# A change to a kernel

A Trainium2 kernel in raw Bass. Each change is traced through the code before it is run; then its result is given, and at the end why.

## The inputs

From the reference program:

~~~python
D_MODEL = 2048
BATCH = 1
SEQ = 256
DEPTH = 1
HEAD_DIM = 128
N_HEADS = 4
BRANCH_WIDTH = N_HEADS * HEAD_DIM
N_BRANCHES = 4
DIFF_DIM = HEAD_DIM // 2
IDX_HEADS = 16
IDX_DIM = 64
TOPK_MAX = 256
DILATED_CONFIGS = ((128, 1), (512, 4), (2048, 16))
N_BUCKETS = 32
MAX_DISTANCE = 2048
BLOCK_Q = 128
RMS_EPS = 1e-6
N_BIAS_HEADS = 3 * N_HEADS
QKV_COLS = 3 * BRANCH_WIDTH
IN_SIZES = (N_BRANCHES * BRANCH_WIDTH, N_BRANCHES * D_MODEL, QKV_COLS, IDX_HEADS * IDX_DIM,
            IDX_DIM, IDX_HEADS, QKV_COLS, N_HEADS, QKV_COLS, QKV_COLS)
IN_OFFSETS = tuple(int(o) for o in np.cumsum(IN_SIZES)[:-1])
N_IN = int(sum(IN_SIZES))
MIX_WIDTH = D_MODEL
GROUP_WIDTH = MIX_WIDTH // 4
N_HEADS_PER_MIXER = GROUP_WIDTH // HEAD_DIM
CHUNK = 128
SHORT_CONV = 3
CONFORMER_CONV = 31
POOL_WINDOWS = (2, 4, 8, 16)
POOL_GROUP = GROUP_WIDTH // len(POOL_WINDOWS)
D_FF = ((8 * D_MODEL // 3 + 255) // 256) * 256
PLE_DIM = 256
EPS = 1e-6
A_COLS = 2 * GROUP_WIDTH
def setup_inputs(seed=0):
    out = dict(first_inputs(seed))
    for name, value in second_inputs(seed + 1).items():
        if name != "x":
            out[name + "_2"] = value
    return out
def setup_inputs(seed=0):
    import zlib
    import numpy as np
    out = dict(_drawn_inputs(seed))
    spreads = {}
    factors = {'diff_lk1': 5.892,
     'diff_lq2': 6.225,
     'diff_subln_w': 3.534,
     'sgu_ln_g_2': 6.134,
     'sgu_ln_b_2': 33.152,
     'sgu_b_2': 4.474,
     'cf_conv_b_2': 5.005,
     'cf_ln_g_2': 3.726,
     'cf_ln_b_2': 8.0,
     'norm_ple_g_2': 34.9,
     'pool_scale_2': 3.158,
     'norm_ffn_g_2': 3.449}
    for name, (base, spread) in spreads.items():
        noise = np.random.default_rng([zlib.crc32(name.encode()), seed]).standard_normal(out[name].shape)
        drawn = base * np.exp(spread * noise) if base else spread * noise
        out[name] = jnp.asarray(drawn.astype(out[name].dtype))
    for name, factor in factors.items():
        out[name] = (out[name] * factor).astype(out[name].dtype)
    return out
~~~

## The kernel

This version passes the check below. Parts that the changes do not touch are left out, as marked.

~~~python
from contextlib import ExitStack
import numpy as np
import concourse.bass as bass
from concourse import mybir
F32 = mybir.dt.float32
F32R = mybir.dt.float32r
I32 = mybir.dt.int32
ACT = mybir.ActivationFunctionType
ALU = mybir.AluOpType
AX = mybir.AxisListType
NEG = -1.0e30
TAKEN = -3.0e38
# ... lines 13 to 28 left out
def flat(ap):
    return ap.rearrange("p a b -> p (a b)")
# ... lines 31 to 34 left out
        self.number, self.name, self.kind, self.W, self.cols, self.parts = number, name, kind, W, cols, parts
        self.first, self.last = first, first + len(parts) - 1
# ... lines 37 to 39 left out
        self.freed = self.crossed = 0
# ... lines 41 to 52 left out
def plan(A):
# ... lines 54 to 109 left out
    def down(js, turn):
# ... lines 111 to 139 left out
    freed, crossed = {True: 0, False: 0}, 0
    for g in groups:
        freed[g.by_act] += g.kind != "S"
        g.freed = freed[g.by_act]
# ... lines 144 to 149 left out
def fills(units):
    def first(name):
# ... lines 152 to 169 left out
        after, slot = free.pop(0)
# ... lines 171 to 194 left out
def build_hybrid(nc, A, C, out, scratch):
    with ExitStack() as ctx:
        def sem(name):
            return ctx.enter_context(nc.semaphore(name))
        def sb(name, shape, dt=F32, where=None):
            return (where or ctx).enter_context(nc.sbuf_tensor(name, shape, dt))
        hi = [sb(f"hi{i}", [128, UNIT], F32R) for i in range(H)]
        raw, lo = [], []
        for i in range(R):
# ... lines 204 to 209 stand in the diff
        for b in range(4):
            with ExitStack() as here:
                sb(f"below raw in Y{b}", [128, b * UNIT], F32, here) if b else None
                in_raw = sb(f"raw in Y{b}", [128, UNIT], F32, here)
            with ExitStack() as here:
                sb(f"below lo in Y{b}", [128, b * UNIT], F32, here) if b else None
# ... lines 216 to 221 stand in the diff
        VC = sb("VC", [128, 93])
# ... lines 223 to 225 left out
        sb("to 64 bytes", [128, 19])
# ... lines 227 to 237 left out
        with ExitStack() as p1:
# ... lines 239 to 242 left out
            YN = sb("YN", [128, 2, 512], F32, p1)
# ... lines 244 to 253 left out
        with ExitStack() as p1:
            GSFH = sb("GSFH", [128, 4, 4, 128], F32R, p1)
            GSFL = sb("GSFL", [128, 4, 4, 128], F32R, p1)
            GCG = sb("GCG", [128, 1024], F32, p1)
# ... lines 258 to 270 left out
        M, THG = [M0[:, :], M1[:, :], M2[:, :], M3[:, :]], [THG0[:, :], THG1[:, :]]
        with ExitStack() as p2:
            sb("below X", [128, 8192], F32, p2)
            X = sb("X", [128, 2, 2048], F32, p2)
            FW = sb("FW", [128, 2048], F32, p2)
        with ExitStack() as p3:
# ... lines 277 to 280 left out
            B = sb("B", [128, 4, 1024], F32, p3)
# ... lines 282 to 285 left out
            SW = sb("SW", [128, 4, 128], F32, p3)
# ... lines 287 to 290 left out
        with ExitStack() as p4:
            S1B = sb("S1B", [128, 512], F32, p4)
            SU3 = sb("SU3", [128, 512], F32, p4)
            CG = sb("CG", [128, 1024], F32, p4)
            THF = sb("THF", [128, 1024], F32, p4)
            HB = sb("HB", [128, 2, 512], F32, p4)
# ... lines 297 to 301 left out
            PP = sb("PP", [128, 2, 256], F32, p4)
# ... lines 303 to 323 left out
        psB = ctx.enter_context(nc.psum_tensor("psB", [128, 2, 1024], F32))
# ... lines 325 to 333 left out
        SUB, lam, pr, s2 = small(1), small(1), small(2), small(2)
# ... lines 335 to 345 left out
        hi_made, lo_made, unit_done = sem("hi_made"), sem("lo_made"), sem("unit_done")
# ... lines 347 to 349 left out
        bank_act, bank_dve, crossed = sem("bank_act"), sem("bank_dve"), sem("crossed")
# ... lines 351 to 367 left out
        flip_turned, flip_high, flip_low = sem("flip_turned"), sem("flip_high"), sem("flip_low")
        branch_added, fw_landed = sem("branch_added"), sem("fw_landed")
        xr_landed = [sem(f"xr_landed{i}") for i in range(4)]
        ss1_made, h_made, ss2_made, ss3_made, ss4_made, ss5_made = [sem(n) for n in (
# ... lines 372 to 378 stand in the diff
        gelu_sq, gelu_in, gelu_th = sem("gelu_sq"), sem("gelu_in"), sem("gelu_th")
# ... lines 380 to 382 left out
        mix_high, mix_low, short_taps = sem("mix_high"), sem("mix_low"), sem("short_taps")
# ... lines 384 to 390 stand in the diff
        half_done, r5_made, scaled_act, scaled_dve, out_stored = [sem(n) for n in (
# ... lines 392 to 402 left out
        def block_of(j):
            return j % 2
        def turned(n):
            return n + 1 - sum(m < n for m in MOVES)
# ... lines 407 to 417 stand in the diff
            return g.name[1] + (GATES if g.name[0] == "S" else 0)
        def copied(g, n):
            return sum_copied, 4 * order(g) + {"P1": 1, "P5": 2, "U2": 3, "U3": 4}[n]
        def opened(m, n):
            return gate_made, 2 * m + {"t1": 1, "t0": 2}[n]
# ... lines 423 to 428 left out
        def up(j, n):
            return up_made, GATES + 3 * j + {"t0": 1, "t1": 2, "hidden": 3}[n]
# ... lines 431 to 434 left out
        def done(name):
            return named[name].last + 1
        def bank(g):
            return psA[:, g.pair, :] if g.pair < 2 else psB[:, 0, :]
        def quarter(g, name):
            n = g.banks[name]
            c = slice(512 * (n % 2), 512 * (n % 2) + 512)
# ... lines 442 to 445 left out
        def halves(g):
            name, n = g.name
# ... lines 448 to 454 stand in the diff
        ATTEND = {s + i: (b, i) for b, s, n in ((0, 32, 6), (1, 43, 6), (2, 59, 11), (3, 75, 6)) for i in range(n)}
        OUT, MIXERS, OUT2 = [named[n].first for n in (("out", 0), ("cf", 0), ("out2", 0))]
        EARLY = (MIXERS + 26, MIXERS + 29, MIXERS + 30)
        ATTENDED = {38: 0, 49: 1, 72: 2, 81: 3}
# ... lines 459 to 474 stand in the diff
        TAPS = [(j, c) for j in range(31) for c in range(2)]
# ... lines 476 to 494 left out
        def cols(f):
            return X[:, :, 512 * f:512 * f + 512]
        def scale_cols(gcol, f):
            return [VC[:, gcol + 4 * f + k:gcol + 4 * f + k + 1] for k in range(4)]
        outv = out[0].rearrange("(t p) n -> p t n", p=128)
        xv = A["x"][0].rearrange("(t p) n -> p t n", p=128)
        def sync_program(e):
# ... lines 502 to 510 left out
            for n in loads[2:]:
# ... lines 512 to 515 left out
                if after:
                    e.wait_ge(unit_done, after)
# ... lines 518 to 521 left out
            for t in range(2):
                for f in (3, 2):
                    fs = slice(512 * f, 512 * f + 512)
                    e.wait_ge(scaled_dve, 2 * t + 4 - f)
# ... lines 526 to 538 stand in the diff
                             (VR[64:68, :], vec("cf_conv_b_2")), (VR[68:72, :], vec("cf_ln_g_2")),
                             (VR[72:76, :], vec("cf_ln_b_2")), (VR[76:80, :], vec("pool_scale_2")),
# ... lines 541 to 544 left out
                e.dma_start(dst, src).then_inc(vr_landed, 16)
            e.wait_ge(rb_filled, 1)
            e.dma_start(RB[0:32, :], A["rel_bias"]).then_inc(rb_landed, 16)
            for dst, src in ((OH[0:33, :, :], C["c_oh"]), (CM[:, :], C["c_cm"]), (FB, rows(A["fox_b_f"], 4)),
                             (LQ[:, 0:64], rows(A["diff_lq1"], 64)), (LQ[:, 64:128], rows(A["diff_lk1"], 64)),
                             (LQ[:, 128:192], rows(A["diff_lq2"], 64)), (LQ[:, 192:256], rows(A["diff_lk2"], 64))):
                e.dma_start(dst, src).then_inc(oh_landed, 16)
# ... lines 552 to 554 left out
            e.dma_start(scratch[8:12, :], G[0:4, 1, :]).then_inc(bias_out, 16)
# ... lines 556 to 577 stand in the diff
            def three(dst, A2, B2, first, last):
                e.matmul(dst, A2[0], B2[0], start=first, stop=False, skip_group_check=True)
                e.matmul(dst, A2[0], B2[1], start=False, stop=False, skip_group_check=True)
                return e.matmul(dst, A2[1], B2[0], start=False, stop=last, skip_group_check=True)
            def operand(name, kb):
                if name in ("branch", "out", "out2", "down"):
                    return YH[kb // 4][:, kb % 4, :], YL[kb // 4][:, kb % 4, :]
# ... lines 585 to 587 left out
            def await_operand(g, i):
# ... lines 589 to 593 left out
                elif name == "branch":
                    e.wait_ge(flip_low, n // 4 + 1)
                elif name == "out":
                    e.wait_ge(flip_low, MERGED + i + 1)
                elif name in ("cf", "v2", "u2", "zd", "scc", "sch", "bg"):
                    e.wait_ge(flip_low, FIRST + i + 1)
                elif name == "out2":
                    e.wait_ge(mix_low, i + 1)
                elif name == "down":
                    e.wait_ge(flip_low, HIDDEN + n // 4 + i + 1)
                elif name == "proj":
                    e.wait_ge(pt_made, 1)
                else:
                    e.wait_ge(flip_low, THIRD + i + 1)
# ... lines 608 to 694 left out
            def mixed(u):
# ... lines 696 to 701 left out
                t0, t1 = slice(0, 128), slice(128, 256)
# ... lines 703 to 754 left out
            def unit(u):
# ... lines 756 to 780 left out
                for j, (_, kb) in enumerate(part):
                    first = i == 0 and j == 0
# ... lines 783 to 887 left out
            def attend(b, i):
                h = value_of(b, i)
                if h is not None:
                    n, hs = HEAD0[b] + h, slice(128 * h, 128 * h + 128)
                    src, v = h % 2, V2[:, b % 2]
# ... lines 893 to 905 left out
                if turn:
                    h, src = turn
# ... lines 908 to 950 left out
            def merge(f):
                src = M[f].rearrange("p (t n) -> p t n", t=2)
# ... lines 953 to 955 left out
            def turn_h(n, f):
                e.wait_ge(flip_low, n)
                flip(lambda t, k: X[:, t, 512 * f + 128 * k:512 * f + 128 * k + 128], 1)
            def spatial():
                ps, z2 = c4(psB[:, 1, :]), B[:, 0, :].rearrange("p (t n) -> p t n", t=2)
                e.wait_ge(sgu_v_made, 1)
                e.wait_ge(sw_made, 1)
                e.wait_ge(flip_low, FIRST + 4)
# ... lines 964 to 972 left out
            def side(u):
# ... lines 974 to 995 left out
                    attended(3)
# ... lines 997 to 1014 stand in the diff
                    channel_sum(psB[:, 0, 0:256], CA, channels_summed)
# ... lines 1016 to 1022 stand in the diff
                    x.then_inc(pool_dotted, 1)
                if u == MIXERS + 28:
                    e.wait_ge(cv_squared, 1)
                    channel_sum(psB[:, 0, 512:768], CB, channels_summed)
# ... lines 1027 to 1040 stand in the diff
                    e.wait_ge(flip_low, HIDDEN + j)
                    flip(lambda t, k: HB[:, t, 128 * k:128 * k + 128], 1)
                if u in TURN3:
                    e.wait_ge(bank_dve, freed(("down", LAST_DOWN + TURN3[u])))
                    e.wait_ge(pt_made, 1)
                    turn_h(THIRD + TURN3[u], TURN3[u])
# ... lines 1047 to 1052 left out
            e.transpose(psB[:, 1, 1008:1024], VN[:, :], ID[0:16, 0:16]).then_inc(nw_turned, 1)
# ... lines 1054 to 1062 left out
        def scalar_program(e):
            steps = [0]
            def finish(x):
                steps[0] += 1
                x.then_inc(act_step, 1)
                e.wait_ge(act_step, steps[0])
            def split(u):
# ... lines 1070 to 1076 left out
                if u >= H:
                    e.wait_ge(unit_done, u - H + 1)
                e.activation(hi[u % H][:, 0:m], raw[slot][:, 0:m], ACT.Copy).then_inc(hi_made, 1)
            def first_split(u, ks):
                for k in ks:
                    s = slice(512 * k, 512 * k + 512)
                    e.wait_ge(first_landed[u][k], 16)
                    e.activation(hi[u][:, s], raw[u][:, s], ACT.Copy).then_inc(first_high if k < 3 else hi_made, 1)
            def high(n, dst, pair, scale):
                ps = c4(psB[:, pair, :])
                e.wait_ge(flip_turned, turned(n))
                if isinstance(scale, float):
                    e.activation(dst, ps, ACT.Copy, scale=scale).then_inc(flip_high, 1)
                else:
                    for k in range(4):
# ... lines 1092 to 1099 stand in the diff
                    e.wait_ge(made, f)
                finish(e.activation(JK, src[:, 0, fs], ACT.Square, accum_out=dst[:, f:f + 1]))
                e.activation(JK, src[:, 1, fs], ACT.Square, accum_out=dst[:, 4 + f:5 + f]).then_inc(made, 1)
# ... lines 1103 to 1110 left out
            def turn_x(f, ks=range(4)):
                for k in ks:
# ... lines 1113 to 1115 left out
                    e.activation(XH[:, c, :], quads[f][:, k, :], ACT.Copy, scale=NW[:, c:c + 1]).then_inc(xh_made, 1)
            def attend(b, i, u):
                h = value_of(b, i)
                if h is not None and b == 2:
                    hs = slice(128 * h, 128 * h + 128)
                    e.wait_ge(values_dotted, HEAD0[b] + h + 1)
                    if h == 0:
                        e.wait_ge(flip_low, 2)
# ... lines 1124 to 1130 left out
                if turn:
# ... lines 1132 to 1136 left out
                    e.activation(PS[:, h % 2, :], PT, ACT.Copy).then_inc(probs_copied, 1)
# ... lines 1138 to 1167 left out
            def side(u):
# ... lines 1169 to 1178 left out
                if u == 6:
                    e.wait_ge(vec_turned, 1)
                    e.activation(VC[:, :], psB[:, 1, 0:93], ACT.Copy)
                    e.activation(CW[:, :], psB[:, 1, 512:636], ACT.Copy, scale=0.5).then_inc(vec_made, 1)
                    e.wait_ge(rx_spread, 1)
                    e.activation(RX[:, :], psB[:, 0, 0:256], ACT.Copy).then_inc(rx_copied, 1)
                if u == 7:
                    e.wait_ge(bias_dotted, 1)
                    e.activation(G[0:8, 0, :], psB[0:8, 0, 0:384], ACT.Copy)
                    e.activation(G[0:4, 1, :], psB[0:4, 0, 512:896], ACT.Copy).then_inc(bias_made, 1)
                if u == 12:
# ... lines 1190 to 1193 left out
                    e.activation(WI2[:, 1, :], SPREAD[:, 1, 0:16], ACT.Copy, scale=rw[:, 1:2]).then_inc(wi_made, 1)
# ... lines 1195 to 1207 left out
                if u == 26:
                    e.wait_ge(cum_dotted, 1)
                    e.activation(cq, OB[:, 0:8], ACT.Copy).then_inc(cq_made, 1)
                if u in ATTEND:
                    attend(*ATTEND[u], u)
                if u in MOVEDA:
# ... lines 1214 to 1225 stand in the diff
                if u == MIXERS + 2:
                    e.wait_ge(sb_dotted, 1)
                    e.activation(SB[:, :], psB[:, 0, 0:256], ACT.Copy).then_inc(sb_made, 1)
                if u in (MIXERS + 6, MIXERS + 15):
                    h = (u - MIXERS - 6) // 9
                    cs = slice(2 * h, 2 * h + 2)
                    e.wait_ge(bank_dve, freed(("cf", h)))
# ... lines 1233 to 1239 stand in the diff
                if u in (MIXERS + 15, MIXERS + 16):
# ... lines 1241 to 1259 left out
                if u == MIXERS + 26:
                    e.wait_ge(channels_summed, 1)
                    e.activation(ST[:, 0, :], psB[:, 0, 0:256], ACT.Copy, scale=1.0 / 512).then_inc(cm_made, 1)
# ... lines 1263 to 1278 left out
                if u in TURN2:
                    f = TURN2[u]
# ... lines 1281 to 1287 stand in the diff
                if u in TURN3:
                    f = TURN3[u]
                    high(THIRD + f, XH[:, 4 * f:4 * f + 4, :], 1, scale_cols(48, f))
            def mixed(u):
# ... lines 1292 to 1294 left out
                first, third, gates_sum = (GS1B, GSU3, GCG) if early else (S1B, SU3, CG)
                if role == "a":
                    e.wait_ge(unit_done, u + 1)
# ... lines 1298 to 1301 left out
                    elif j:
                        e.wait_ge(*up(j - 1, "hidden"))
                    else:
                        e.wait_ge(sf_low, 2)
                    e.activation(first[:, :], quarter(g, "A"), ACT.Copy).then_inc(sum_copied, 1)
                elif role == "x":
                    e.wait_ge(unit_done, u + 1)
                    if j and early:
                        e.wait_ge(*gates(j - 1, "N2"))
                    elif j:
                        e.wait_ge(*up(j - 1, "hidden"))
                    e.activation(gates_sum[:, 512:1024], quarter(g, "C"), ACT.Copy).then_inc(sum_copied, 1)
                elif role == "f":
                    e.wait_ge(unit_done, u + 1)
                    e.activation(gates_sum[:, 0:512], quarter(g, "A"), ACT.Copy).then_inc(sum_copied, 1)
                elif role == "e":
                    e.wait_ge(unit_done, u + 1)
                    if j and early:
                        e.wait_ge(*opened(j - 1, "t1"))
                    e.activation(third[:, :], quarter(g, "A"), ACT.Copy).then_inc(sum_copied, 1)
                elif role == "p0" and early:
# ... lines 1323 to 1326 left out
                    e.wait_ge(*opened(j, "t1"))
# ... lines 1328 to 1477 left out
        def vector_program(e):
            steps = [0]
            def finish(x):
                steps[0] += 1
                x.then_inc(dve_step, 1)
                e.wait_ge(dve_step, steps[0])
# ... lines 1484 to 1514 left out
            def mixed(u):
# ... lines 1516 to 1521 left out
                def form(dst, p, q):
# ... lines 1523 to 1525 left out
                    e.tensor_tensor(of[dst], of[p], of[q], ALU.subtract).then_inc(form_made, 1)
# ... lines 1527 to 1541 left out
            def gate_up(u):
# ... lines 1543 to 1546 left out
                if role == "d":
                    e.wait_ge(*copied(g, "U3"))
                    finish(e.tensor_tensor(sums1, sums1, third[:, :], ALU.add))
                    e.wait_ge(unit_done, g.first + STEPS.index("p3") + 1)
                    e.tensor_tensor(sums1, sums1, quarter(g, "D"), ALU.add).then_inc(gate_made, 1)
                elif role == "p0":
                    e.wait_ge(unit_done, g.first + STEPS.index("d") + 1)
# ... lines 1554 to 1559 left out
            def ended(g):
                name, j = g.name
                e.wait_ge(unit_done, g.last + 1)
                e.wait_ge(*copied(g, "P1"))
                if name == "gs":
                    e.tensor_tensor(GS1B[:, :], GS1B[:, :], quarter(g, "B"), ALU.add).then_inc(up_made, 1)
# ... lines 1566 to 1577 stand in the diff
                finish(e.tensor_tensor(T[:, :, :], XH[:, 0:8, :].bitcast(F32), XL[:, 0:8, :].bitcast(F32), ALU.add))
                e.tensor_tensor(S3, A11, A21, ALU.subtract)
                finish(e.tensor_tensor(S1, A21, A22, ALU.add))
                finish(e.tensor_tensor(S2, S1, A11, ALU.subtract))
                e.tensor_tensor(S4, A12, S2, ALU.subtract).then_inc(sf_sum, 1)
            def forms_low(n):
                F, FH, FL = (GSS, GSFH, GSFL) if n == 1 else (SS, SFH, SFL)
                e.wait_ge(sf_high, n)
                e.tensor_tensor(FL[:, :, :, :], F[:, :, :, :], FH[:, :, :, :].bitcast(F32), ALU.subtract).then_inc(sf_low, 1)
            def low(n, dst, dstH, pair, scale):
                ps, dH = c4(psB[:, pair, :]), dstH.bitcast(F32)
                e.wait_ge(flip_high, n + 1)
                if isinstance(scale, float):
                    e.scalar_tensor_tensor(out=dst, in0=ps, scalar=scale, in1=dH, op0=ALU.mult,
                                           op1=ALU.subtract).then_inc(flip_low, 1)
                else:
                    for k in range(4):
# ... lines 1595 to 1606 stand in the diff
                for q in range(4):
                    x = e.scalar_tensor_tensor(out=to[:, :, q, :], in0=m[:, :, q, :], scalar=scale, in1=h[:, :, q, :],
                                               op0=ALU.mult, op1=ALU.subtract)
                x.then_inc(flip_low, 1)
# ... lines 1611 to 1625 left out
            def first_split(u, ks):
                for k in ks:
# ... lines 1628 to 1632 left out
                    e.tensor_tensor(lo[u][:, s], raw[u][:, s], hi[u][:, s].bitcast(F32),
                                    ALU.subtract).then_inc(first_low if k < 3 else lo_made, 1)
# ... lines 1635 to 1815 left out
            def side(u):
# ... lines 1817 to 1824 left out
                if u == 6:
                    e.wait_ge(vec_made, 1)
                    e.tensor_scalar(SUB, VC[:, 80:81], 0.4, None, ALU.mult).then_inc(sub_made, 1)
# ... lines 1828 to 1846 left out
                if u == 25:
                    finish(e.tensor_scalar(SC[:, :], SC[:, :], -2.0e38, NEG, ALU.is_gt, ALU.mult))
                    e.wait_ge(softlog_made, 1)
                    e.scalar_tensor_tensor(out=ls, in0=FF, scalar=0.0, in1=ex, op0=ALU.min, op1=ALU.subtract).then_inc(ls_made, 1)
# ... lines 1851 to 1859 left out
                if u in ATTENDED and ATTENDED[u] < 3:
                    b = ATTENDED[u]
                    if b == 2:
                        e.wait_ge(diff_scaled, 1)
# ... lines 1864 to 1875 stand in the diff
                    f = MERGE[u]
                    low(MERGED + f, YL[f], YH[f], 1, 0.5)
                if u == MIXERS:
# ... lines 1879 to 1890 stand in the diff
                if u in CONV:
# ... lines 1892 to 1898 left out
                if u == MIXERS + 15:
                    gelu_end(B[:, 0, :], B[:, 1, :], 1)
                    finish(e.tensor_reduce(gm, B[:, 0, :].rearrange("p (g d) -> p g d", g=8), AX.X, ALU.add))
                    e.tensor_scalar(gm, gm, -1.0 / 128, None, ALU.mult).then_inc(sgu_stats, 1)
                if u == MIXERS + 17:
# ... lines 1904 to 1906 left out
                    finish(e.tensor_scalar(gy, gy, 0.5, None, ALU.mult))
# ... lines 1908 to 1914 stand in the diff
                    gelu_poly(B[:, 3, :], B[:, 2, :], 2)
# ... lines 1916 to 1920 left out
                if u == MIXERS + 26:
                    e.wait_ge(cm_made, 1)
                    e.tensor_tensor(CA[:, :, :], CA[:, :, :], over(ST[:, 0, :], 4), ALU.subtract).then_inc(ca_centered, 1)
                if u == MIXERS + 28:
# ... lines 1925 to 1930 left out
                    e.wait_ge(sb_made, 1)
# ... lines 1932 to 1956 left out
                if u in TURN2:
                    f = TURN2[u]
                    low(SECOND + f, XL[:, 4 * f:4 * f + 4, :], XH[:, 4 * f:4 * f + 4, :], 1, scale_cols(32, f))
                if u == BEGIN[0] + 3:
                    e.wait_ge(ss3_made, 4)
                    row_sums(ss3, v2)
                    mean_eps(v2, 2048)
# ... lines 1964 to 1973 stand in the diff
                if u in TURN3:
                    f = TURN3[u]
                    low(THIRD + f, XL[:, 4 * f:4 * f + 4, :], XH[:, 4 * f:4 * f + 4, :], 1, scale_cols(48, f))
# ... lines 1977 to 1982 left out
            def post(g):
# ... lines 1984 to 1998 left out
                elif name == "branch":
                    b, f = n // 4, n % 4
                    e.wait_ge(unit_done, g.last + 1)
                    if b == 0:
                        e.wait_ge(bank_act, freed(("gate", f)))
                        if f == 0:
                            e.wait_ge(flip_low, 3)
                        else:
                            e.wait_ge(flip_turned, turned(3))
# ... lines 2008 to 2017 left out
                elif name == "out":
                    e.wait_ge(unit_done, g.last + 1)
                    e.wait_ge(xr_landed[n], 16)
                    e.tensor_tensor(cols(n), cols(n), ps.rearrange("p (t n) -> p t n", t=2), ALU.add).then_inc(bank_dve, 1)
# ... lines 2022 to 2027 stand in the diff
                    e.wait_ge(sb_made, 1)
                    e.tensor_tensor(CA[:, cs, :], c4(ps)[:, 0:2, :], over(SB[:, :], 2), ALU.mult)
                    e.tensor_tensor(CB[:, cs, :], c4(ps)[:, 2:4, :], over(SB[:, :], 2), ALU.mult).then_inc(bank_dve, 1)
                elif name == "u2":
                    e.wait_ge(unit_done, g.last + 1)
                    e.tensor_tensor(c4(B[:, 3, :]), c4(ps), over(SB[:, :], 4), ALU.mult).then_inc(bank_dve, 1)
                elif name == "zd":
                    e.memset(PA[:, :, 0:16], 0.0)
                    e.wait_ge(unit_done, g.last + 1)
                    e.tensor_tensor(PA[:, :, 16:272], c4(ps), over(SB[:, :], 4), ALU.mult).then_inc(bank_dve, 1)
                elif name == "scc":
# ... lines 2039 to 2045 stand in the diff
                elif name == "sch":
                    e.memset(SCt[:, :, 0:2], 0.0)
                    e.wait_ge(unit_done, g.last + 1)
                    e.wait_ge(bank_act, freed(("scc", 0)))
                    e.tensor_tensor(SCt[:, :, 2:258], c4(ps), c4(B[:, 0, :]), ALU.mult).then_inc(bank_dve, 1)
                elif name == "bg":
                    t = c4(B[:, 3, :])
                    e.wait_ge(unit_done, g.last + 1)
                    e.tensor_tensor(t, c4(ps), c4(B[:, 2, :]), ALU.mult).then_inc(bank_dve, 1)
                    part_low(t, 1, 1.0, 4)
                elif name == "out2":
                    e.wait_ge(unit_done, g.last + 1)
                    for t in range(2):
                        c = slice(512 * n, 512 * n + 512)
# ... lines 2060 to 2070 stand in the diff
                        th = THF[:, 512 * t:512 * t + 512]
# ... lines 2072 to 2076 left out
                        e.scalar_tensor_tensor(out=X[:, t, fs], in0=th, scalar=0.5, in1=X[:, t, fs], op0=ALU.mult,
# ... lines 2078 to 2089 left out
            for u in range(n_units):
# ... lines 2091 to 2099 left out
                if u == GATE_SUMS:
                    e.wait_ge(flip_turned, turned(3))
                    input_forms(GXT, GSS)
                if u == SUMS:
                    e.wait_ge(flip_low, SECOND + 2)
# ... lines 2105 to 2192 left out
~~~

## The check

Each version is built for the chip and then run in the instruction-level simulator with its race detector on. The run must end, and the outputs must be finite and agree with the reference within bounds. A version can fail by a data race, a semaphore race, a deadlock, NaN or inf, wrong values, a read of memory that it has not written, or a refusal by the build. The simulator fills memory that was never written with NaN and refuses most reads of bytes that still belong to an earlier tile. The race detector takes semaphore waits and drains, with what follows from them, as order. Queue order serves between TensorE's matmuls and transposes, except in the row-tile case below; on another engine it does not order a compute instruction's write after an earlier compute instruction's read, whatever the distance. It also counts as data races, when nothing orders them, two engines on one PSUM bank and 32-partition quadrant, reads included; two matmuls from different row tiles of one tiling mode into one bank and quadrant; and two Pool instructions in which different Q7 cores both read or both write the same 16 partitions, the cores being counted from each operand's start partition. A wait on an engine's compute instruction covers its earlier compute instructions. Most reads of SBUF or PSUM bytes last written under another tensor's name are refused, padding included.

## Change 1, to the kernel above

~~~diff
--- before.py
+++ after.py
@@ -204,6 +204,8 @@
             with ExitStack() as here:
                 raw.append(sb(f"raw{i}", [128, UNIT], F32, here))
             lo.append(sb(f"lo{i}", [128, UNIT], F32R))
+        with ExitStack() as here:
+            in_X = sb("squares in X", [128, 4, 2, 1024], F32, here)
         XHL = sb("XHL", [128, 16, 2, 256], F32R)
         XH, XL = XHL[:, :, 0, :], XHL[:, :, 1, :]
         blocks = []
@@ -216,6 +218,7 @@
                 blocks.append((in_raw, sb(f"lo in Y{b}", [128, UNIT], F32R, here)))
         YHL = sb("YHL", [128, 4, 2, 4, 256], F32R)
         YH, YL = [[YHL[:, b, n, :, :] for b in range(4)] for n in range(2)]
+        PT2 = blocks[3][0][:, 512:1024].rearrange("p (k t) -> p k t", k=2)
         PH, PL = YHL[:, 3, 0, 0:2, :], YHL[:, 3, 1, 0:2, :]
         ID = sb("ID", [128, 128])
         TR = sb("TR", [128, 256])
@@ -372,7 +375,7 @@
             "ss1_made", "h_made", "ss2_made", "ss3_made", "ss4_made", "ss5_made")]
         srd_made, sb_dotted, sb_made = sem("srd_made"), sem("sb_dotted"), sem("sb_made")
         mixers_landed = sem("mixers_landed")
-        sw_turned, sw_made = sem("sw_turned"), sem("sw_made")
+        sw_made = sem("sw_made")
         conv_tanh, conv_taps, channels_summed, cm_made, ca_centered, cv_squared = [sem(n) for n in (
             "conv_tanh", "conv_taps", "channels_summed", "cm_made", "ca_centered", "cv_squared")]
         ca_normed, cn_made = sem("ca_normed"), sem("cn_made")
@@ -384,7 +387,7 @@
         ffn_scales, p_landed, p_turned, ph_made, pt_made = [sem(n) for n in (
             "ffn_scales", "p_landed", "p_turned", "ph_made", "pt_made")]
         form_made, sf_sum, sf_high, sf_low = [sem(n) for n in ("form_made", "sf_sum", "sf_high", "sf_low")]
-        squares_turned, squares_moved = sem("squares_turned"), sem("squares_moved")
+        squares_turned, squares_moved = sem("squares_turned"), [sem(f"squares_moved{i}") for i in range(2)]
         sum_copied, gate_made, up_made, gates_ready = [sem(n) for n in ("sum_copied", "gate_made", "up_made", "gates_ready")]
         fg_tanh, ple_scale, ple_tanh, ple_sum, fg_landed = [sem(n) for n in (
             "fg_tanh", "ple_scale", "ple_tanh", "ple_sum", "fg_landed")]
@@ -407,11 +410,16 @@
         def squared(n):
             return 2 * MOVES.index(n) + 2
         def landed_square(n):
-            return 256 * (MOVES.index(n) + 1)
+            i = MOVES.index(n)
+            return squares_moved[i % 2], 256 * (i // 2 + 1)
+        def by_squares(x):
+            return x.rearrange("p (r k t c) -> p r k t c", r=4, k=4, t=2)
         def turning(b):
-            return blocks[b][0][:, 1024:2048].rearrange("p (r k t c) -> p r k t c", r=4, k=4, t=2)
+            return by_squares(blocks[b][0][:, 1024:2048])
+        def spare(f):
+            return in_X[:, (3, 2, 3)[f], :, :]
         def moved(x):
-            return flat(x).rearrange("p (q m c) -> p m q c", q=4, m=8)
+            return x.rearrange("p (q m c) -> p m q c", q=4, m=8)
         def ordered(x):
             return x.rearrange("p k (t q c) -> p (k t) q c", t=2, q=4)
         def order(g):
@@ -448,7 +456,7 @@
             dst, n = (QI, n + 1) if name == "qi" else ({"q": QT, "k": KT}[name], n % 2)
             return dst[:, 2 * n:2 * n + 2, :]
         MERGED, FIRST, SECOND, HIDDEN, THIRD = 4, 8, 12, 16, 27
-        MOVES = (0, 1, 2)
+        MOVES = (0, 1, 2, FIRST, FIRST + 1, FIRST + 2, SECOND, SECOND + 1, SECOND + 2) + tuple(HIDDEN + j for j in range(10)) + (THIRD, THIRD + 1)
         HEADS = {13 + 2 * n: range(4 * n, 4 * n + 4) for n in range(4)}
         TOPK = {21 + n: (2 * n, 2 * n + 1) for n in range(4)}
         FORGET = {27 + h: h for h in range(4)}
@@ -459,16 +467,19 @@
         MOVEDA = {42: 0, 53: 1, 76: 2}
         LAST_GATES = named["gs", GATES - 1].first
         MERGE = {LAST_GATES + 3: 0, LAST_GATES + 5: 1, OUT: 2, OUT + 1: 3}
-        TURN1 = {OUT + 6 + 4 * f: f for f in range(4)}
-        TURN2 = {OUT2 + 6 + 4 * f: f for f in range(4)}
+        TURN1 = {OUT + 18: 3}
+        TURN2 = {OUT2 + 18: 3}
         BEGIN = [named["S", j].first for j in range(11)]
         LAST_DOWN = 4 * LAST_TURN
-        TURN3 = {named["down", LAST_DOWN + f].last + 2: f for f in range(4)}
-        TURNH = {named["down", 4 * j - 4].first + 1: j for j in range(1, 11)}
-        TURNH[BEGIN[1] + 3] = 0
+        TURN3 = {named["down", LAST_DOWN + f].last + 6 - f: f for f in (2, 3)}
+        MOVEDX = {OUT + 8 + 4 * f: (FIRST, f, 16) for f in range(3)}
+        MOVEDX.update({OUT2 + 8 + 4 * f: (SECOND, f, 32) for f in range(3)})
+        MOVEDX.update({named["down", LAST_DOWN + f].last + 5: (THIRD, f, 48) for f in range(2)})
+        TURNH = {named["down", LAST_DOWN].first + 1: 10}
+        MOVEDH = {BEGIN[j + 1] + 8: j for j in range(10)}
         ENDED = {g.last + 1: g for g in groups if g.kind == "S"}
         GATE_SUMS = named["gate", 2].first
-        SUMS = OUT2 + 10
+        SUMS = OUT2 + 12
         FORMS_LOW = {GATE_SUMS + 1: 1, SUMS + 1: 2}
         P_TURN = named["down", LAST_DOWN].first + 3
         PLE = named["ple", 0].first
@@ -526,13 +537,15 @@
                     e.dma_start(outv[:, t, fs], PJ[:, t, fs]).then_inc(out_stored, 16)
             e.wait_ge(out_stored, 8 * 16)
         def gpsimd_program(e):
-            def move(n, b, dst):
-                squares, to = turning(b), flat(dst[:, :, :]).rearrange("p (q n) -> p q n", q=4)
+            def move(n, squares, dst):
+                to = dst.rearrange("p (q n) -> p q n", q=4)
                 e.wait_ge(squares_turned, squared(n))
                 for q in range(4):
                     for r in range(4):
                         e.dma_start(to[32 * r:32 * r + 32, q, :],
-                                    squares[32 * q:32 * q + 32, r, :, :, :]).then_inc(squares_moved, 16)
+                                    squares[32 * q:32 * q + 32, r, :, :, :]).then_inc(landed_square(n)[0], 16)
+            def move_x(first, f):
+                move(first + f, by_squares(spare(f)[:, 0, :]), spare(f)[:, 1, :])
             e.wait_ge(unit_done, 1)
             for dst, src in ((VR[0:16, :], vec("norm_w")), (VR[16:32, :], vec("norm_mix_g_2")),
                              (VR[32:48, :], vec("norm_ffn_g_2")), (VR[48:64, :], vec("norm_ple_g_2")),
@@ -556,22 +569,36 @@
             e.wait_ge(bias_out, 32)
             e.dma_start(BT[:, :, :], bass.AP(scratch.tensor, scratch.offset, [[1, 128], [384, 12], [1, 256]])).then_inc(bt_landed, 16)
             for b in range(3):
-                move(b, b, YN)
+                move(b, turning(b), flat(YN[:, :, :]))
             e.wait_ge(flip_turned, turned(MERGED + 3))
             for f in range(4):
                 e.dma_start(cols(f), xv[:, :, 512 * f:512 * f + 512]).then_inc(xr_landed[f], 16)
                 if f == 0:
                     e.dma_start(FW[:, :], rows(A["final_norm_w"], 2048)).then_inc(fw_landed, 16)
+            for f in range(3):
+                move_x(FIRST, f)
             e.wait_ge(unit_done, done(("out", 3)))
             e.wait_ge(srd_made, 1)
             e.dma_start(LG[:, 0, :], rows(A["sgu_ln_g_2"], 512)).then_inc(mixers_landed, 16)
             e.dma_start(LG[:, 1, :], rows(A["sgu_ln_b_2"], 512)).then_inc(mixers_landed, 16)
             e.dma_start(BS[:, :], rows(A["sgu_b_2"], 512)).then_inc(mixers_landed, 16)
             e.dma_start(PW[:, :, :], A["pool_w_2"][0].rearrange("g c d -> c g d")).then_inc(mixers_landed, 16)
-            e.dma_start(B[:, 1, 0:512].rearrange("p (h s) -> p h s", h=4),
-                        A["sgu_w_2"][0].rearrange("h t s -> t h s")).then_inc(mixers_landed, 16)
+            for r in range(4):
+                e.dma_start(B[32 * r:32 * r + 32, 1, 0:512].rearrange("p (m c) -> p m c", m=16),
+                            A["sgu_w_2"][0][:, :, 32 * r:32 * r + 32].rearrange("h (q i) s -> i (h q) s", i=32)
+                            ).then_inc(mixers_landed, 16)
+            for f in range(3):
+                move_x(SECOND, f)
             e.wait_ge(unit_done, done(("out2", 3)))
-            e.dma_start(PP[:, :, :], A["p_2"][0, 0].rearrange("(t p) c -> p t c", p=128)).then_inc(p_landed, 16)
+            for r in range(4):
+                for k in range(2):
+                    c = 128 * k + 32 * r
+                    e.dma_start(PP[32 * r:32 * r + 32, k, :].rearrange("p (m c) -> p m c", m=8),
+                                A["p_2"][0, 0][:, c:c + 32].rearrange("(m i) c -> i m c", i=32)).then_inc(p_landed, 16)
+            for j in range(10):
+                move(HIDDEN + j, turning(block_of(j)), flat(HB[:, :, :]))
+            for f in range(2):
+                move_x(THIRD, f)
             e.wait_ge(unit_done, done(("down", LAST_DOWN + 3)))
             e.dma_start(FG[:, :], rows(A["final_norm_g_2"], 2048)).then_inc(fg_landed, 16)
         def tensor_program(e):
@@ -997,18 +1024,12 @@
                 if u in MERGE:
                     merge(MERGE[u])
                 if u in TURN1:
-                    e.wait_ge(h_made, TURN1[u] + 1)
+                    e.wait_ge(h_made, 4)
                     turn_h(FIRST + TURN1[u], TURN1[u])
                 if u == MIXERS + 2:
                     e.wait_ge(srd_made, 1)
                     e.wait_ge(ss2_made, 4)
                     e.matmul(psB[:, 0, 0:256], ONE, ST[:, 0, :], start=True, stop=True).then_inc(sb_dotted, 1)
-                if u == MIXERS + 5:
-                    e.wait_ge(mixers_landed, 5 * 16)
-                    e.wait_ge(sb_made, 1)
-                    for h in range(4):
-                        x = e.transpose(psB[:, 0, 128 * h:128 * h + 128], B[:, 1, 128 * h:128 * h + 128], ID[:, :])
-                    x.then_inc(sw_turned, 1)
                 if u == MIXERS + 26:
                     e.wait_ge(conv_taps, 124)
                     e.wait_ge(sw_made, 1)
@@ -1016,7 +1037,7 @@
                 if u == MIXERS + 28:
                     ps, w4 = c4(psB[:, 1, :]), c4(B[:, 3, :])
                     e.wait_ge(pool_ready, 1)
-                    e.wait_ge(mixers_landed, 5 * 16)
+                    e.wait_ge(mixers_landed, 8 * 16)
                     e.wait_ge(sgu_made, 1)
                     for g in range(4):
                         x = e.matmul(ps[:, g, :], PW[:, g, :], w4[:, g, :], start=True, stop=True)
@@ -1027,14 +1048,6 @@
                 if u in TURN2:
                     e.wait_ge(bank_dve, freed(("out2", TURN2[u])))
                     turn_h(SECOND + TURN2[u], TURN2[u])
-                if u == P_TURN:
-                    ps = psB[:, 1, 0:512].rearrange("p (k t) -> p k t", k=2)
-                    e.wait_ge(p_landed, 16)
-                    e.wait_ge(flip_low, HIDDEN + 11)
-                    for k in range(2):
-                        for t in range(2):
-                            x = e.transpose(ps[:, k, 128 * t:128 * t + 128], PP[:, t, 128 * k:128 * k + 128], ID[:, :])
-                    x.then_inc(p_turned, 1)
                 if u in TURNH:
                     j = TURNH[u]
                     e.wait_ge(*up(j, "hidden"))
@@ -1092,8 +1105,15 @@
                         x = e.activation(dst[:, k, :], ps[:, k, :], ACT.Copy, scale=scale[k])
                     x.then_inc(flip_high, 1)
             def high_moved(n, dst, src, scale):
-                e.wait_ge(squares_moved, landed_square(n))
-                e.activation(ordered(dst), moved(src[:, :, :]), ACT.Copy, scale=scale).then_inc(flip_high, 1)
+                e.wait_ge(*landed_square(n))
+                if isinstance(scale, list):
+                    for k in range(4):
+                        x = e.activation(dst[:, k, :].rearrange("p (t q c) -> p t q c", t=2, q=4),
+                                         src.rearrange("p (q k t c) -> p k t q c", q=4, k=4, t=2)[:, k, :, :, :],
+                                         ACT.Copy, scale=scale[k])
+                    x.then_inc(flip_high, 1)
+                    return
+                e.activation(ordered(dst), moved(src), ACT.Copy, scale=scale).then_inc(flip_high, 1)
             def squares(f, src, dst, made):
                 fs = slice(512 * f, 512 * f + 512)
                 if f:
@@ -1214,12 +1234,15 @@
                     b = MOVEDA[u]
                     if b == 2:
                         e.wait_ge(sub_made, 1)
-                    high_moved(b, YH[b], YN, SUB if b == 2 else 0.5)
+                    high_moved(b, YH[b], flat(YN[:, :, :]), SUB if b == 2 else 0.5)
                 if u in ATTENDED and ATTENDED[u] == 3:
                     high(3, YH[3], 0, 0.5)
                 if u in MERGE:
                     f = MERGE[u]
                     high(MERGED + f, YH[f], 1, 0.5)
+                if u in MOVEDX:
+                    first, f, g = MOVEDX[u]
+                    high_moved(first + f, XH[:, 4 * f:4 * f + 4, :], spare(f)[:, 1, :], scale_cols(g, f))
                 if u in TURN1:
                     f = TURN1[u]
                     high(FIRST + f, XH[:, 4 * f:4 * f + 4, :], 1, scale_cols(16, f))
@@ -1233,7 +1256,7 @@
                     e.activation(CB[:, cs, :], CB[:, cs, :], ACT.Tanh, scale=0.5).then_inc(conv_tanh, 1)
                 if u == MIXERS + 12:
                     e.wait_ge(bank_act, freed(("v2", 0)))
-                    e.wait_ge(sw_turned, 1)
+                    e.wait_ge(sw_made, 1)
                     gelu_inner(B[:, 0, :], B[:, 1, :])
                 if u == MIXERS + 14:
                     gelu_outer(B[:, 1, :], 1)
@@ -1281,7 +1304,10 @@
                     high(SECOND + f, XH[:, 4 * f:4 * f + 4, :], 1, scale_cols(32, f))
                 if u == P_TURN:
                     e.wait_ge(p_turned, 1)
-                    e.activation(PH, psB[:, 1, 0:512].rearrange("p (k t) -> p k t", k=2), ACT.Copy).then_inc(ph_made, 1)
+                    e.activation(PH, PT2, ACT.Copy).then_inc(ph_made, 1)
+                if u in MOVEDH:
+                    j = MOVEDH[u]
+                    high_moved(HIDDEN + j, YH[block_of(j)], flat(HB[:, :, :]), 1.0)
                 if u in TURNH:
                     j = TURNH[u]
                     high(HIDDEN + j, YH[block_of(j)], 1, 1.0)
@@ -1566,12 +1592,16 @@
                     return
                 e.tensor_tensor(S1B[:, :], S1B[:, :], quarter(g, "B"), ALU.add).then_inc(up_made, 1)
                 e.wait_ge(*gate(j, "gated"))
-                e.wait_ge(flip_turned, turned(HIDDEN + j - 1))
                 e.scalar_tensor_tensor(out=HB[:, 1, :], in0=quarter(g, "A"), scalar=r2h[:, 1:2], in1=CG2, op0=ALU.mult,
                                        op1=ALU.mult).then_inc(up_made, 1)
                 e.wait_ge(*up(j, "t0"))
                 e.scalar_tensor_tensor(out=HB[:, 0, :], in0=S1B[:, :], scalar=r2h[:, 0:1], in1=CG1, op0=ALU.mult,
                                        op1=ALU.mult).then_inc(up_made, 1)
+                if j < 10:
+                    e.wait_ge(*up(j, "t1"))
+                    turn_squares(HB, turning(block_of(j)), 1)
+                    e.wait_ge(*up(j, "hidden"))
+                    turn_squares(HB, turning(block_of(j)), 0)
             def input_forms(T, F):
                 A11, A12, A21, A22 = [T[:, k:k + 4, t:t + 128] for t in (0, 128) for k in (0, 4)]
                 S1, S2, S3, S4 = [F[:, n, :, :] for n in range(4)]
@@ -1595,12 +1625,24 @@
                         x = e.scalar_tensor_tensor(out=dst[:, k, :], in0=ps[:, k, :], scalar=scale[k], in1=dH[:, k, :],
                                                    op0=ALU.mult, op1=ALU.subtract)
                     x.then_inc(flip_low, 1)
-            def turn_squares(src, b, t):
-                e.transpose(turning(b)[:, :, :, t, :].rearrange("p r k c -> p k r c"),
+            def turn_squares(src, to, t):
+                e.transpose(to[:, :, :, t, :].rearrange("p r k c -> p k r c"),
                             src[:, t, :].rearrange("p (k r c) -> p k r c", k=4, r=4)).then_inc(squares_turned, 1)
+            def turn_x_squares(f):
+                for t in range(2):
+                    turn_squares(cols(f), by_squares(spare(f)[:, 0, :]), t)
             def low_moved(n, dst, dstH, src, scale):
-                to, m, h = ordered(dst), moved(src[:, :, :]), ordered(dstH).bitcast(F32)
                 e.wait_ge(flip_high, n + 1)
+                if isinstance(scale, list):
+                    to, h = [x.rearrange("p k (t q c) -> p k t q c", t=2, q=4) for x in (dst, dstH.bitcast(F32))]
+                    m = src.rearrange("p (q k t c) -> p k t q c", q=4, k=4, t=2)
+                    for k in range(4):
+                        for t in range(2):
+                            x = e.scalar_tensor_tensor(out=to[:, k, t, :, :], in0=m[:, k, t, :, :], scalar=scale[k],
+                                                       in1=h[:, k, t, :, :], op0=ALU.mult, op1=ALU.subtract)
+                    x.then_inc(flip_low, 1)
+                    return
+                to, m, h = ordered(dst), moved(src), ordered(dstH).bitcast(F32)
                 if scale is None:
                     e.tensor_tensor(to, m, h, ALU.subtract).then_inc(flip_low, 1)
                     return
@@ -1864,12 +1906,12 @@
                     else:
                         e.wait_ge(heads_read, heads_before(b, 4))
                     for t in range(2):
-                        turn_squares(YN, b, t)
+                        turn_squares(YN, turning(b), t)
                 if u in MOVEDA:
                     b = MOVEDA[u]
                     if b == 2:
                         e.wait_ge(sub_made, 1)
-                    low_moved(b, YL[b], YH[b], YN, SUB if b == 2 else 0.5)
+                    low_moved(b, YL[b], YH[b], flat(YN[:, :, :]), SUB if b == 2 else 0.5)
                 if u in ATTENDED and ATTENDED[u] == 3:
                     low(3, YL[3], YH[3], 0, 0.5)
                 if u in MERGE:
@@ -1879,12 +1921,17 @@
                     mix_scales()
                 if u == MIXERS + 2:
                     e.memset(HP[:, :, 0:30], 0.0)
+                if u in MOVEDX:
+                    first, f, g = MOVEDX[u]
+                    kb = slice(4 * f, 4 * f + 4)
+                    low_moved(first + f, XL[:, kb, :], XH[:, kb, :], spare(f)[:, 1, :], scale_cols(g, f))
                 if u in TURN1:
                     f = TURN1[u]
                     low(FIRST + f, XL[:, 4 * f:4 * f + 4, :], XH[:, 4 * f:4 * f + 4, :], 1, scale_cols(16, f))
                 if u == MIXERS + 5:
-                    e.wait_ge(sw_turned, 1)
-                    e.tensor_tensor(SW[:, :, :], psB[:, 0, 0:512].rearrange("p (h s) -> p h s", h=4),
+                    e.wait_ge(mixers_landed, 8 * 16)
+                    finish(e.transpose(B[:, 1, 512:1024], B[:, 1, 0:512]))
+                    e.tensor_tensor(SW[:, :, :], B[:, 1, 512:1024].rearrange("p (h s) -> p h s", h=4),
                                     over(TR[:, 0:128], 4), ALU.mult).then_inc(sw_made, 1)
                 if u == MIXERS + 6:
                     conv_start(0)
@@ -1908,7 +1955,7 @@
                     e.tensor_tensor(gm, gm, gy, ALU.mult).then_inc(sgu_stats, 1)
                 if u == MIXERS + 20:
                     e.wait_ge(sgu_applied, 2)
-                    e.wait_ge(mixers_landed, 5 * 16)
+                    e.wait_ge(mixers_landed, 8 * 16)
                     finish(e.tensor_tensor(z2, z2, over(LG[:, 0, :], 2), ALU.mult))
                     e.tensor_tensor(z2, z2, over(LG[:, 1, :], 2), ALU.add).then_inc(sgu_v_made, 1)
                 if u == MIXERS + 22:
@@ -1964,10 +2011,16 @@
                     rsqrt(v2, rr_, w2_)
                     finish(e.tensor_scalar(hr2, rr_, 0.5, None, ALU.mult))
                     e.tensor_tensor(r2h, hr2, rr_, ALU.mult).then_inc(ffn_scales, 1)
+                if u == P_TURN - 1:
+                    e.wait_ge(p_landed, 8 * 16)
+                    e.wait_ge(unit_done, done(("S", 10)))
+                    e.transpose(flat(PT2), flat(PP[:, :, :])).then_inc(p_turned, 1)
                 if u == P_TURN:
                     e.wait_ge(ph_made, 1)
-                    e.tensor_tensor(PL, psB[:, 1, 0:512].rearrange("p (k t) -> p k t", k=2), PH.bitcast(F32),
-                                    ALU.subtract).then_inc(pt_made, 1)
+                    e.tensor_tensor(PL, PT2, PH.bitcast(F32), ALU.subtract).then_inc(pt_made, 1)
+                if u in MOVEDH:
+                    j = MOVEDH[u]
+                    low_moved(HIDDEN + j, YL[block_of(j)], YH[block_of(j)], flat(HB[:, :, :]), None)
                 if u in TURNH:
                     j = TURNH[u]
                     low(HIDDEN + j, YL[block_of(j)], YH[block_of(j)], 1, 1.0)
@@ -2022,6 +2075,9 @@
                     e.wait_ge(ss1_made, n + 1)
                     e.wait_ge(fw_landed, 16)
                     e.tensor_tensor(cols(n), cols(n), over(FW[:, 512 * n:512 * n + 512], 2), ALU.mult).then_inc(h_made, 1)
+                    if n < 3:
+                        e.wait_ge(h_made, n + 1)
+                        turn_x_squares(n)
                 elif name == "cf":
                     cs = slice(2 * n, 2 * n + 2)
                     e.wait_ge(unit_done, g.last + 1)
@@ -2039,7 +2095,7 @@
                     gelu_end(B[:, 3, :], B[:, 2, :], 2)
                     ps, t4 = [x.rearrange("p (h t s) -> p h t s", h=4, t=2) for x in (psB[:, 1, :], B[:, 2, :])]
                     e.wait_ge(spatial_dotted, 1)
-                    e.wait_ge(mixers_landed, 5 * 16)
+                    e.wait_ge(mixers_landed, 8 * 16)
                     e.tensor_tensor(t4[:, :, 0, :], ps[:, :, 0, :], c4(BS[:, :]), ALU.add)
                     finish(e.tensor_tensor(t4[:, :, 1, :], ps[:, :, 1, :], c4(BS[:, :]), ALU.add))
                     e.tensor_tensor(B[:, 3, :], B[:, 3, :], B[:, 2, :], ALU.mult).then_inc(sgu_made, 1)
@@ -2060,11 +2116,17 @@
                         x = e.scalar_tensor_tensor(out=X[:, t, c], in0=X[:, t, c], scalar=r1[:, t:t + 1],
                                                    in1=ps[:, 512 * t:512 * t + 512], op0=ALU.mult, op1=ALU.add)
                     x.then_inc(bank_dve, 1)
+                    if n < 3:
+                        e.wait_ge(bank_dve, g.freed)
+                        turn_x_squares(n)
                 elif name == "down":
                     f = n % 4
                     e.wait_ge(unit_done, g.last + 1)
                     e.wait_ge(bank_dve, g.freed - 1)
                     e.tensor_tensor(cols(f), cols(f), ps.rearrange("p (t n) -> p t n", t=2), ALU.add).then_inc(bank_dve, 1)
+                    if n in (LAST_DOWN, LAST_DOWN + 1):
+                        e.wait_ge(bank_dve, g.freed)
+                        turn_x_squares(f)
                 elif name == "ple" and n < 3:
                     fs = slice(512 * n, 512 * n + 512)
                     for t in range(2):
~~~

### Trace

1. Hunks in order.
- `in_X` [128,4,2,1024] F32 is opened and closed just before `XHL`.
- `PT2` is placed in `blocks[3][0]`.
- `sw_turned` is dropped, and `squares_moved` becomes two semaphores. `landed_square`, `by_squares`, `spare` and `moved` follow.
- `MOVES` grows to 21 entries. TURN1/2/3, TURNH and SUMS change; MOVEDX and MOVEDH are new.
- Pool: `move` and `move_x`, sgu_w and p_2 loaded in blocks, and hidden moves into `HB`.
- PE: the SW and P transposes are removed.
- ACT: scale list in `high_moved`, PH from `PT2`, MOVEDX and MOVEDH.
- DVE: square transposes in `ended` and in posts out/out2/down, list form of `low_moved`, SW and P transposes.
- `mixers_landed` goes from 5*16 to 8*16.

2. Space and alias. `in_X` is 8192 words per partition and `XHL` is 16*2*256 = 8192 words. It is closed before `XHL` opens, so both start at one address and nothing grows. Slot s covers words 2048s to 2048s+2047, which are kb 4s to 4s+3 of XHL. `(3, 2, 3)[f]` gives kb 12-15, 8-11, 12-15. Squares are written, moved and read through `in_X`. The mixers' XH/XL reads come after f=2 and f=3 have rewritten kb 8-15 under XHL, so no byte is read under a foreign name.

3. Are the old XH readers finished when squares land in slot 3? Post of out 0 waits `unit_done, g.last + 1`, later than every gate unit on PE. For SECOND, out2 follows all the mixers. For THIRD, down LAST_DOWN follows S 10. Each case closes on that wait.

4. Slot reuse, FIRST. f=0 squares go to slot 3 and are read at OUT+8; f=1 uses slot 2, read at OUT+12. f=2 squares go into slot 3 around OUT+12. By then DVE has waited `flip_high, n + 1` in `low_moved` of f=0, which covers ACT's read and, through ACT's wait, the DMAs. The f=2 move waits `squares_turned`, covering DVE's own f=0 read. The slot is free.

5. Does ACT's f=2 write of XH 8:12 (slot 2, OUT+16) race with DVE's f=1 read of `spare(1)[:, 1, :]` (OUT+12)? The f=2 transposes come from the post of out 2, near the same iteration. Even if DVE runs side before post, the transposes at out 2's last unit, OUT+11, precede the read at OUT+12, and ACT's landed wait does not cover it. Either way, ACT's squares for out 3 need DVE's later out 3 result before that write. The loop heads are left out, so some doubt stays. For f=3, PE waits `flip_low, n` (11) and ACT waits `flip_turned`. For THIRD f=2, PE waits flip_low 29, which follows the f=1 low. Those two are ordered outright.

6. Counts. `turned(3)`=1 and `turned(7)`=8-3=5. `turned(11)`=12-6=6, `turned(15)`=16-9=7, `turned(26)`=27-19=8, `turned(29)`=30-21=9, `turned(30)`=10. PE flips in order: 3, 4-7, 11, 15, 26, 29, 30, which is ten. All agree.
`squared`: index 0 gives 2, index 3 (FIRST) gives 8, index 20 gives 42. DVE makes 21*2 = 42 increments in the same order.

7. Can a landed wait be met by other increments? Index 3 is on semaphore 1 for 512, index 4 on semaphore 0 for 768, index 20 on semaphore 0 for 2816. Each move is 16 DMAs of 16, so 256. Move i+2 on the same semaphore needs squares that DVE makes after `low_moved` of i, and that one waited `flip_high` from ACT. So wait i is over before those increments begin.

8. Flip order at the end. TURNH used ("down", 4j-4) up to j=10, so LAST_DOWN is 36. It holds blocks 9 and 10, two units per group. With first F: TURNH 10 at F+1, P_TURN F+3, MOVEDX at F+7 and F+8, TURN3 f=2 at F+5+4=F+9 and f=3 at F+7+3=F+10. The order is 26, 27, 28, 29, 30. SUMS moves to OUT2+12, the unit of SECOND+1's MOVEDX, just as it sat on TURN2's f=1 at OUT2+10. `e.wait_ge(flip_low, SECOND + 2)` therefore keeps its position relative to the side work.

9. Hidden blocks. `ended(j)` writes HB[1] as "t1" and HB[0] as "hidden"; each transpose waits for its own half. The target is the upper 1024 words of Y block j%2, i.e. YL. Its last PE reader is down block j-2, before S j, and `unit_done, g.last + 1` covers it. Pool writes HB only after both transposes. ACT then writes YH after landing, and DVE writes YL after flip_high, so the DMA sources are already read.
For j=0, 1 the previous use is out2, before S 0. For j=9 the move is at BEGIN[10]+8, before F.

10. The `flip_turned` wait on HB is gone. What orders the HB write of j+1 after DVE's own read in `low_moved` j? DVE queue order does not serve. The wait `gate(j, "gated")` is met by work of the later steps in S j+1, issued after BEGIN[j+1]+8, and covers earlier DVE work. ACT's read came before that through flip_high. PE still reads HB only for j=10, and no rewrite follows. Whether the "gated" step is late enough rests partly on unseen STEPS.

11. Layout. The x transpose gives partition 32q+col, free (r,k,t,token). The move puts it at partition 32r+col, free (q,k,t,c). `high_moved` writes k, (t q c), which is token 128t+32q+c. This is correct. The list path takes each k alone because each k has its own scale column; XH's k stride is 512 and will not merge with t; the DVE form also fixes t, leaving q and c.
YH's k stride is 256, so `ordered` merges (k t).

12. SW. B[32r+i, 32(4h+q)+c] = w[h, 32q+i, 32r+c]. The Trainium skill's VectorE page says the DVE transpose turns 32x32 blocks independently, so the result at 32r+c is w[h, 32q+i, 32r+c], the wanted s-by-t form. The h and q strides, 16384 and 4096, merge. `finish` orders the transpose before the multiply. ACT overwrites B[:,1] only after `sw_made`. DMAs on `mixers_landed`: 2+1+1+4 = 8, and every printed wait is 8*16.

13. P. PP[32r+i, k, 32m+c] = p[32m+i, 128k+32r+c], and the block transpose gives channel on partition and token along free. Eight DMAs match `8 * 16`. PT2 is words 512-1023 of Y3, PH 0-511, PL 1024-1535: disjoint. Y3's last PE read before P comes no later than S 10, covered by `done(("S", 10))`. PT2 is written and read under raw in Y3.

14. Deadlock. Pool runs FIRST moves, mixer loads, SECOND moves, PP, HIDDEN, THIRD, FG; producers follow that order, and p_landed comes long before F+2. cf unit 2 wants flip_low 11, supplied at OUT+16. PE's lost `sb_made` wait at MIXERS+5 is restored before bank 0's reuse at MIXERS+26, through cf's post (which waits sb_made) and `conv_taps`.

15. Weighing. No fault was found. The riskiest access is ACT's XH 8:12 write over slot 2 against DVE's f=1 read. ACT's squares for out 3, which need DVE's out 3 result first, likely close it. The HB rewrite is second. The forecast is a pass, with a race as the likeliest alternative.

Verdict before the run: it passes the check (chance of passing: 76 in 100).

### Result

The version passed the check. It also gave the right result on a Trainium2 chip.

## Why change 1 passed

A near version failed with a semaphore race:

~~~text
SemaphoreRace: Pool (I-17482) increments semaphore 238:squares_moved from 1024 to 1040 and is not ordered after Activation (I-1923)'s wait for it >= 1024, which can be met by Pool (I-17465) (incremented it to 784), Pool (I-17466) (incremented it to 800), Pool (I-17467) (incremented it to 816), Pool (I-17468) (incremented it to 832), Pool (I-17469) (incremented it to 848), Pool (I-17470) (incremented it to 864), Pool (I-17471) (incremented it to 880), Pool (I-17472) (incremented it to 896), Pool (I-17473) (incremented it to 912), Pool (I-17474) (incremented it to 928), Pool (I-17475) (incremented it to 944), Pool (I-17476) (incremented it to 960), Pool (I-17477) (incremented it to 976), Pool  [cut]
~~~

From that version to this one:

~~~diff
--- before.py
+++ after.py
@@ -388,5 +388,5 @@
             "ffn_scales", "p_landed", "p_turned", "ph_made", "pt_made")]
         form_made, sf_sum, sf_high, sf_low = [sem(n) for n in ("form_made", "sf_sum", "sf_high", "sf_low")]
-        squares_turned, squares_moved = sem("squares_turned"), sem("squares_moved")
+        squares_turned, squares_moved = sem("squares_turned"), [sem(f"squares_moved{i}") for i in range(2)]
         sum_copied, gate_made, up_made, gates_ready = [sem(n) for n in ("sum_copied", "gate_made", "up_made", "gates_ready")]
         fg_tanh, ple_scale, ple_tanh, ple_sum, fg_landed = [sem(n) for n in (
@@ -411,5 +411,6 @@
             return 2 * MOVES.index(n) + 2
         def landed_square(n):
-            return 256 * (MOVES.index(n) + 1)
+            i = MOVES.index(n)
+            return squares_moved[i % 2], 256 * (i // 2 + 1)
         def by_squares(x):
             return x.rearrange("p (r k t c) -> p r k t c", r=4, k=4, t=2)
@@ -471,5 +472,5 @@
         BEGIN = [named["S", j].first for j in range(11)]
         LAST_DOWN = 4 * LAST_TURN
-        TURN3 = {named["down", LAST_DOWN + f].last + 2: f for f in (2, 3)}
+        TURN3 = {named["down", LAST_DOWN + f].last + 6 - f: f for f in (2, 3)}
         MOVEDX = {OUT + 8 + 4 * f: (FIRST, f, 16) for f in range(3)}
         MOVEDX.update({OUT2 + 8 + 4 * f: (SECOND, f, 32) for f in range(3)})
@@ -543,5 +544,5 @@
                     for r in range(4):
                         e.dma_start(to[32 * r:32 * r + 32, q, :],
-                                    squares[32 * q:32 * q + 32, r, :, :, :]).then_inc(squares_moved, 16)
+                                    squares[32 * q:32 * q + 32, r, :, :, :]).then_inc(landed_square(n)[0], 16)
             def move_x(first, f):
                 move(first + f, by_squares(spare(f)[:, 0, :]), spare(f)[:, 1, :])
@@ -1105,5 +1106,5 @@
                     x.then_inc(flip_high, 1)
             def high_moved(n, dst, src, scale):
-                e.wait_ge(squares_moved, landed_square(n))
+                e.wait_ge(*landed_square(n))
                 if isinstance(scale, list):
                     for k in range(4):
~~~

The easiest place to break is the wait on moved squares. DVE makes the squares of `FIRST + 1` in the post of `out` 1, and nothing there waits for ACT to finish its wait for `FIRST`.

The near version had one `squares_moved`, with a target of 256 * 4 = 1024 for `FIRST` (index 3). Its message names the next increment, 1024 to 1040, as unordered after Activation's wait for >= 1024. That increment is likely the first of the next move's 16 DMAs. Such an increment is safe when it is ordered after the wait or after the increments that the wait counted; here it is ordered after neither, since Pool does not wait for its own moves to land. The DMA page warns of the same thing: two DMAs in flight on one semaphore can meet a count before the earlier data has landed.

This version returns `squares_moved[i % 2], 256 * (i // 2 + 1)`. `FIRST` waits for 512 on semaphore 1, and `FIRST + 1` waits for 768 on semaphore 0. The next user of semaphore 1 is index 5. Pool first needs `e.wait_ge(squares_turned, squared(n))` for 12. DVE makes those squares after `low_moved` of `FIRST`, whose `e.wait_ge(flip_high, n + 1)` comes after ACT's wait. A distance of two moves is therefore ordered, while a distance of one was not. The near version's other differing line, `TURN3`, bears on issue positions, not on this pair.

The trace in hindsight. The forecast was right. Step 7 decided it: it asked whether a landed wait can be met by other increments, and its targets 512, 768 and 2816 recount correctly, as do the 256 per move, the 42 squares and the ten PE flips of step 6. Step 5 rested on loop heads and posts that are left out, step 8 on an inferred two units per `down` group, step 10 on the unseen position of "gated", and step 14 on the unseen `conv_taps` lines. The pass settles that the checker finds no race at the XH 8:12 write or the `HB` rewrite; it does not show which unseen line orders them. The chip run gave the right result but proves no ordering.

To carry over. When a chain of DMA groups shares a completion semaphore, check for each wait whether the next group's increments on that same semaphore are ordered after the wait or after the increments that it counts. With two semaphores in turn, follow the chain from the consumer's wait, or from the increments that it counts, to the group two places later.
